# A change to a kernel

A Trainium2 kernel in Tile for eight cores. Each change is traced through the code before it is run; then its result is given, and at the end why.

## The inputs

From the reference program:

~~~python
D_MODEL = 1024
BATCH = 1
SEQ = 1024
DEPTH = 1
GRID_W = 64
CTX_LEN = 256
HEAD_DIM = 64
NA_HEADS = 8
NA_WIDTH = NA_HEADS * HEAD_DIM
NA_WIN_H = 8
NA_WIN_W = 16
HY_WIDTH = D_MODEL // 2
HY_ORDER = 2
HY_SHORT = 3
HY_EMB = 33
HY_BANDS = (HY_EMB - 1) // 2
HY_FFN = 64
HY_FAST_DECAY = 0.3
HY_SLOW_DECAY = 1.5
HY_TARGET = 1e-2
HY_FILTER_SCALE = 0.008
HY_PROJ = (HY_ORDER + 1) * HY_WIDTH
FFN_HIDDEN = -(-(8 * D_MODEL) // (3 * 256)) * 256
N_MOD = 6
ROPE_THETA = 10000.0
RMS_EPS = 1e-6
NEG_INF = -1e30
IN_SPLITS = (NA_WIDTH, 2 * NA_WIDTH, 3 * NA_WIDTH, 3 * NA_WIDTH + HY_WIDTH,
             3 * NA_WIDTH + 2 * HY_WIDTH, 3 * NA_WIDTH + HY_PROJ, 3 * NA_WIDTH + HY_PROJ + D_MODEL)
IN_WIDTH = 3 * NA_WIDTH + HY_PROJ + 2 * D_MODEL
kernel_name = 'hybrid_na_hyena_dit_block'
_drawn_inputs = setup_float32
def setup_float32(seed: int = 0) -> dict:
    key = jax.random.key(0)
    ks = jax.random.split(key, 32)
    f32 = jnp.float32
    def nrm(k, shape, scale):
        return jax.random.normal(k, shape, f32) * scale
    return {
        'x': nrm(ks[0], (BATCH, SEQ, D_MODEL), 1.0),
        'c': nrm(ks[1], (BATCH, D_MODEL), 1.0),
        'ctx': nrm(ks[2], (BATCH, CTX_LEN, D_MODEL), 1.0),
        'c_ctx': nrm(ks[3], (D_MODEL,), 1.0),
        'w_ada': nrm(ks[4], (DEPTH, D_MODEL, N_MOD * D_MODEL), D_MODEL ** -0.5),
        'b_ada': nrm(ks[5], (DEPTH, N_MOD * D_MODEL), 0.02),
        'norm1_g': 1.0 + nrm(ks[6], (DEPTH, D_MODEL), 0.02),
        'norm2_g': 1.0 + nrm(ks[7], (DEPTH, D_MODEL), 0.02),
        'w_in': nrm(ks[8], (DEPTH, D_MODEL, IN_WIDTH), D_MODEL ** -0.5),
        'na_rpb': nrm(ks[9], (DEPTH, NA_HEADS, 2 * NA_WIN_H - 1, 2 * NA_WIN_W - 1), 0.1),
        'hy_conv_w': nrm(ks[10], (DEPTH, HY_SHORT, HY_PROJ), HY_SHORT ** -0.5),
        'hy_conv_b': nrm(ks[11], (DEPTH, HY_PROJ), 0.02),
        'hy_ffn_w1': nrm(ks[12], (DEPTH, HY_EMB, HY_FFN), HY_EMB ** -0.5),
        'hy_ffn_b1': nrm(ks[13], (DEPTH, HY_FFN), 0.1),
        'hy_ffn_w2': nrm(ks[14], (DEPTH, HY_FFN, HY_FFN), HY_FFN ** -0.5),
        'hy_ffn_b2': nrm(ks[15], (DEPTH, HY_FFN), 0.1),
        'hy_sin_freq': 1.0 + nrm(ks[16], (DEPTH, HY_FFN), 0.05),
        'hy_ffn_w3': nrm(ks[17], (DEPTH, HY_FFN, 2 * HY_ORDER * HY_WIDTH), HY_FILTER_SCALE),
        'hy_bias': nrm(ks[18], (DEPTH, HY_ORDER, HY_WIDTH), 0.2),
        'w_na_o': nrm(ks[19], (DEPTH, NA_WIDTH, D_MODEL), NA_WIDTH ** -0.5),
        'w_hy_o': nrm(ks[20], (DEPTH, HY_WIDTH, D_MODEL), HY_WIDTH ** -0.5),
        'w_out': nrm(ks[21], (DEPTH, D_MODEL, D_MODEL), D_MODEL ** -0.5),
        'ffn_w1': nrm(ks[22], (DEPTH, D_MODEL, FFN_HIDDEN), D_MODEL ** -0.5),
        'ffn_w3': nrm(ks[23], (DEPTH, D_MODEL, FFN_HIDDEN), D_MODEL ** -0.5),
        'ffn_w2': nrm(ks[24], (DEPTH, FFN_HIDDEN, D_MODEL), FFN_HIDDEN ** -0.5),
        'final_g': 1.0 + nrm(ks[25], (D_MODEL,), 0.02),
    }
def setup_float32(seed=0):
    import zlib
    import numpy as np
    out = dict(_drawn_inputs(seed))
    spreads = {}
    factors = {'norm1_g': 3.081, 'norm2_g': 6.051, 'na_rpb': 8.0, 'final_g': 2.835}
    for name, (base, spread) in spreads.items():
        noise = np.random.default_rng([zlib.crc32(name.encode()), seed]).standard_normal(out[name].shape)
        drawn = base * np.exp(spread * noise) if base else spread * noise
        out[name] = __import__('jax').numpy.asarray(drawn.astype(out[name].dtype))
    for name, factor in factors.items():
        out[name] = (out[name] * factor).astype(out[name].dtype)
    return out
def setup_inputs():
    return {k: jnp.asarray(v).astype(jnp.bfloat16) for k, v in setup_float32(0).items()}
~~~

## The kernel

This version passes the check below.

~~~python
import math
import numpy as np
import ml_dtypes
import concourse.bass as bass
from concourse.libnrt import PhysicalAddress, get_dma_mask_from_physical, logical_to_physical_core_id
from concourse import mybir
F32 = mybir.dt.float32
BF = mybir.dt.bfloat16
ACT = mybir.ActivationFunctionType
ALU = mybir.AluOpType
AX = mybir.AxisListType
NEG = -1e30
NRING = 15
NR2 = 4
GROUPS = [list(range(8))]
COLWIN = (0, 8, 24, 32)
def input_shard_spec():
    return {
        "na_rpb": (None, ("core_a", "core_b", "hbm"), None, None),
        "hy_bias": (None, None, ("core_a", "core_b", "hbm")),
        "w_ada": (None, None, ("core_a", "core_b", "hbm")),
        "b_ada": (None, ("core_a", "core_b", "hbm")),
    }
def _bf(a):
    return np.ascontiguousarray(np.asarray(a, np.float32)).astype(ml_dtypes.bfloat16)
def _constants():
    out = {}
    ident = np.eye(128, dtype=np.float32)
    selqI = np.zeros((128, 64), np.float32)
    selqP = np.zeros((128, 64), np.float32)
    selkI = np.zeros((128, 64), np.float32)
    selkP = np.zeros((128, 64), np.float32)
    for d in range(64):
        selqI[d, d] = 0.125
        selkI[64 + d, d] = 1.0
        if d % 32 < 16:
            s, v = d + 16, -1.0
        else:
            s, v = d - 16, 1.0
        selqP[s, d] = 0.125 * v
        selkP[64 + s, d] = v
    out["sel"] = _bf(np.concatenate([ident, selqI, selqP, selkI, selkP], 1))
    t = np.arange(1024)
    inv = 10000.0 ** (-np.arange(16, dtype=np.float64) / 16)
    rows, cols = t // 64, t % 64
    ang = np.zeros((64, 1024))
    for d in range(64):
        pos = rows if d < 32 else cols
        ang[d] = pos * inv[d % 16]
    cs = np.concatenate([np.cos(ang), np.sin(ang)], 1)
    out["rope"] = np.concatenate([cs, cs], 0).astype(np.float32)
    augq = np.zeros((16, 1024), np.float32)
    order = t.reshape(2, 8, 4, 16)[:, ::-1].transpose(0, 2, 1, 3).reshape(-1)
    augq[rows[order], t] = 1.0
    start = np.clip(np.arange(16) - 4, 0, 8)
    augk = np.full((16, 1024), NEG, np.float32)
    for r in range(16):
        augk[r, (rows >= start[r]) & (rows < start[r] + 8)] = 0.0
    out["aug"] = _bf(np.concatenate([augq, augk], 1))
    out["neg"] = _bf(np.full((64, 736), NEG, np.float32))
    L = 1024
    tl = np.linspace(0.0, 1.0, L)
    w = 2.0 * math.pi * np.arange(L) / L
    bands = np.linspace(1e-4, 15, 16)
    z = np.concatenate([tl[:, None], np.cos(bands * w[:, None]), np.sin(-bands * w[:, None])], 1)
    zf = z.T.astype(np.float32)
    zh = zf.astype(ml_dtypes.bfloat16).astype(np.float32)
    out["z"] = _bf(np.concatenate([zh, zf - zh], 0))
    mn, mx = math.log(1e-2) / 1.5, math.log(1e-2) / 0.3
    deltas = np.abs(np.linspace(mn, mx, 512))
    decay = np.exp(-tl[:, None] * deltas) / 1024.0
    p = np.arange(128)[:, None]
    tile = np.arange(8)[None, :]
    tt = 256 * (tile % 4) + 2 * p + tile // 4
    out["decay"] = np.ascontiguousarray(decay[tt].reshape(128, 8, 8, 64).transpose(2, 0, 1, 3)).reshape(8, 128, 512).astype(np.float32)
    s = np.arange(512)
    f = np.arange(512)
    we = np.pi / 2048 * np.outer(2 * s, 2 * f + 1)
    wo = np.pi / 2048 * np.outer(2 * s + 1, 2 * f + 1)
    def blk(m):
        return m.reshape(4, 128, 512).transpose(1, 0, 2)
    ff = np.stack([blk(np.cos(we)), blk(np.sin(we)), blk(np.cos(wo)), blk(np.sin(wo))], 1)
    out["ff"] = _bf(ff.reshape(128, 4 * 4 * 512))
    fi = np.stack([blk(np.cos(we).T), blk(np.sin(we).T)], 1)
    out["fi"] = _bf(fi.reshape(128, 2 * 4 * 512))
    return out
def kernel(tc, ins, outs):
    nc = tc.nc
    out = outs[0]
    C = {k: nc.inline_tensor(v, name="cst_" + k) for k, v in _constants().items()}
    pid = nc.sync.partition_id()
    from contextlib import ExitStack
    W = {k: ins[k] for k in ins}
    w_in = W["w_in"][0].rearrange("(k p) n -> p k n", p=128)
    w_ada = W["w_ada"][0].rearrange("(k p) n -> p k n", p=128)
    es = ExitStack()
    s1p = ExitStack()
    per = es.enter_context(tc.sbuf_pool(name="per", bufs=1))
    wt = es.enter_context(tc.sbuf_pool(name="wt", bufs=NRING))
    ps1 = s1p.enter_context(tc.sbuf_pool(name="ps1", bufs=1))
    def wslot(shape, name, dt=BF):
        return wt.tile(shape, dt, name=name, tag="w")
    dr = es.enter_context(tc.tile_pool(name="dr", bufs=1, space=bass.MemoryType.DRAM))
    def P(shape, dt, name, pool=per, **k):
        return pool.tile(shape, dt, name=name, **k)
    s1 = ExitStack()
    sL0 = ExitStack()
    sA = sL0.enter_context(tc.sbuf_pool(name="sE", bufs=1))
    def dup(ap, n):
        return bass.AP(ap.tensor, ap.offset, [[0, n]] + [list(a) for a in ap.ap])
    ET = mybir.EngineType
    ms_ctx = ExitStack()
    ms_ctx.enter_context(tc.manual_schedule(engines={ET.PE, ET.Activation, ET.DVE, ET.Pool, ET.SP}))
    crow = P([16, 128], BF, "crow", ps1)
    nc.scalar.dma_start(out=crow[0:8, :], in_=W["c"][0].rearrange("(k p) -> k p", p=128))
    nc.scalar.dma_start(out=crow[8:16, :], in_=W["c_ctx"].rearrange("(k p) -> k p", p=128))
    xhs = [wslot([128, 4, 1024], "xh") for _ in range(2)]
    xt = [xhs[i // 4][:, i % 4] for i in range(8)]
    xd = W["x"][0].rearrange("(t p) d -> p t d", p=128)
    def load_x(h):
        nc.sync.dma_start(out=xhs[h // 2][:, 2 * (h % 2):2 * (h % 2) + 2], in_=xd[:, 2 * h:2 * h + 2])
    sel = P([128, 384], BF, "sel")
    nc.sync.dma_start(out=sel[:], in_=C["sel"][:, :])
    load_x(0)
    zt = P([66, 1024], BF, "zt", sA)
    nc.sync.dma_start(out=zt[:], in_=C["z"][:, :])
    load_x(1)
    wads = []
    for h in range(2):
        wads.append(wslot([128, 4, 768], "wad"))
        nc.sync.dma_start(out=wads[h][:], in_=w_ada[:, 4 * h:4 * h + 4, :])
    ident = sel[:, 0:128]
    selqI, selqP = sel[:, 128:192], sel[:, 192:256]
    selkI, selkP = sel[:, 256:320], sel[:, 320:384]
    wqk = wslot([128, 8, 6, 64], "wqk")
    wv = w_in[:, :, 0:3072].rearrange("p k (s n) -> p k s n", s=6)
    for sl in range(6):
        nc.sync.dma_start(out=wqk[:, :, sl, :], in_=wv[:, :, sl, bass.ds(pid * 64, 64)])
    frow = P([3, 128], BF, "frow", ps1)
    for i, nm in enumerate(("hy_sin_freq", "hy_ffn_b1", "hy_ffn_b2")):
        nc.gpsimd.dma_start(out=frow[i:i + 1, :].rearrange("a (g c) -> a g c", g=2), in_=W[nm][0:1, :].unsqueeze(1).to_broadcast([1, 2, 64]))
    w1b = P([66, 64], BF, "w1b", sA)
    nc.gpsimd.dma_start(out=w1b[:], in_=dup(W["hy_ffn_w1"][0], 2))
    w2b = P([128, 64], BF, "w2b", sA)
    nc.gpsimd.dma_start(out=w2b[:], in_=dup(W["hy_ffn_w2"][0], 2))
    bad = P([12, 128], BF, "bad", ps1)
    nc.gpsimd.dma_start(out=bad[:], in_=dup(W["b_ada"][0].rearrange("(b p) -> b p", p=128), 2))
    rows = P([24, 128], BF, "rows", ps1)
    for i, nm in enumerate(("norm1_g", "norm2_g")):
        nc.gpsimd.dma_start(out=rows[8 * i:8 * i + 8, :], in_=W[nm][0].rearrange("(k p) -> k p", p=128))
    nc.gpsimd.dma_start(out=rows[16:24, :], in_=W["final_g"].rearrange("(k p) -> k p", p=128))
    t1d = dr.tile([64, 736], BF, name="t1d")
    nc.gpsimd.dma_start(out=t1d[:], in_=C["neg"][:, :])
    hyb = P([1, 128], BF, "hyb", sA)
    nc.gpsimd.dma_start(out=hyb[:], in_=W["hy_bias"].rearrange("a b c -> a (b c)"))
    mh = P([128, 1], F32, "mh")
    nc.vector.memset(mh[:], -0.5)
    psS = s1.enter_context(tc.psum_pool(name="psS", bufs=2))
    psT = s1.enter_context(tc.psum_pool(name="psT", bufs=2))
    psM = s1.enter_context(tc.psum_pool(name="psM", bufs=2))
    alt = [0]
    def M(shape=(128, 512), dt=F32, name="M"):
        return psM.tile(list(shape), dt, name=name, tag="M")
    def T(shape=(128, 512), dt=F32, name="T"):
        return psT.tile(list(shape), dt, name=name, tag="T")
    def E(shape=(128, 512), dt=F32):
        alt[0] ^= 1
        return M(shape, dt) if alt[0] else T(shape, dt)
    warm = psS.tile([128, 1024], F32, name="warm", tag="S")
    def keep_warm(n):
        for i in range(n):
            nc.tensor.matmul(warm[:, 0:384], ident, sel[:], start=True, stop=True)
    junkA = P([128, 1024], BF, "junkA", sA)
    def stat(x_):
        ss = sA.tile([128, 1], F32, name="ss", tag="ss", bufs=12)
        nc.scalar.activation(junkA[:], x_, ACT.Square, accum_out=ss[:])
        ms = sA.tile([128, 1], F32, name="ms", tag="ms", bufs=12)
        nc.gpsimd.tensor_scalar(ms[:], ss[:], 1.0 / 1024, 1e-6, ALU.mult, ALU.add)
        rs = sA.tile([128, 1], F32, name="rs", tag="rs", bufs=12)
        nc.gpsimd.tensor_tensor(out=rs[:], in0=ms[:], in1=mh[:], op=ALU.pow)
        return rs
    hTs = [wslot([128, 8, 512], "hT") for _ in range(2)]
    rss = {}
    def scale(i):
        nc.vector.tensor_scalar(xt[i], xt[i], rss[i][:], None, ALU.mult)
    def trans(i, act=False):
        pT = E([128, 8, 128], BF)
        for k in range(8):
            nc.tensor.transpose(pT[:, k, :], xt[i][:, 128 * k:128 * k + 128], ident)
        o = hTs[i // 4][:, :, 128 * (i % 4):128 * (i % 4) + 128]
        if act:
            nc.scalar.copy(o, pT[:])
        else:
            nc.vector.tensor_copy(o, pT[:])
    idf = P([128, 128], F32, "idf")
    nc.vector.tensor_copy(idf[:], ident)
    keep_warm(4)
    pc0 = T([128, 16], BF)
    nc.tensor.transpose(pc0[:, 0:16], crow[:], ident[0:16, 0:16])
    sil = P([128, 16], F32, "sil")
    nc.scalar.activation(sil[:], pc0[:, 0:16], ACT.Silu)
    silq = P([128, 8, 2, 2], BF, "silq")
    sv = sil[:].rearrange("p (v k) -> p k v", v=2)
    nc.vector.tensor_copy(silq[:, :, 0, :], sv)
    nc.vector.tensor_tensor(out=silq[:, :, 1, :], in0=sv, in1=silq[:, :, 0, :], op=ALU.subtract)
    for i in range(4):
        rss[i] = stat(xt[i])
    pt = T([128, 28], BF)
    vec = P([128, 36], F32, "vec")
    fgc = vec[:, 28:36]
    nc.tensor.transpose(pt[:, 0:3], frow[:], ident[0:3, 0:3])
    nc.vector.tensor_copy(vec[:, 25:28], pt[:, 0:3])
    frq = P([128, 3], F32, "frq", sA)
    nc.vector.tensor_scalar(frq[:, 0:1], vec[:, 25:26], 1.0 / (2 * math.pi), None, ALU.mult)
    for i in range(2):
        nc.vector.tensor_tensor(out=frq[:, 1 + i:2 + i], in0=frq[:, 0:1], in1=vec[:, 26 + i:27 + i], op=ALU.mult)
    scale(0)
    scale(1)
    trans(0)
    p1 = psS.tile([128, 1024], F32, name="p1", tag="S")
    for g in range(2):
        nc.tensor.matmul(p1[64 * g:64 * g + 64, 0:512], w1b[:], zt[:, 512 * g:512 * g + 512], start=True, stop=True)
    MAGIC = 12582912.0
    SC = 6.283185
    def sin_layer(ps, i, name):
        u = P([128, 512], F32, "su", sA)
        nc.vector.tensor_scalar(u[:], ps[:, 0:512], frq[:, 0:1], frq[:, 1 + i:2 + i], ALU.mult, ALU.add)
        r = P([128, 512], F32, "sr", sA)
        nc.vector.tensor_scalar(r[:], u[:], MAGIC, MAGIC, ALU.add, ALU.subtract)
        nc.vector.tensor_tensor(out=u[:], in0=u[:], in1=r[:], op=ALU.subtract)
        h = P([128, 512], BF, name, sA)
        nc.scalar.activation(h[:], u[:], ACT.Sin, scale=SC)
        return h
    scale(2)
    trans(1)
    scale(3)
    trans(2)
    trans(3)
    pm = T([128, 6, 4])
    for b in range(6):
        for k in range(8):
            nc.tensor.matmul(pm[:, b, :], wads[k // 4][:, k % 4, 128 * b:128 * b + 128], silq[:, k].rearrange("p h v -> p (h v)"), start=(k == 0), stop=(k == 7))
    mlo = P([128, 6, 2], F32, "mlo")
    nc.vector.tensor_copy(mlo[:], pm[:, :, 2:4])
    mcol = P([128, 2, 6], F32, "mcol")
    nc.vector.tensor_tensor(out=mcol[:].rearrange("p v b -> p b v"), in0=pm[:, :, 0:2], in1=mlo[:], op=ALU.add)
    pmr = T([12, 128])
    nc.tensor.transpose(pmr[:, 0:128], mcol[:].rearrange("p v b -> p (v b)"), idf[:])
    mr = P([12, 128], F32, "mr", ps1)
    nc.vector.tensor_tensor(out=mr[:], in0=pmr[:, 0:128], in1=bad[:], op=ALU.add)
    for i in (0, 2):
        nc.vector.tensor_copy(xhs[1][0:12, i, 0:1], mr[:, 0:1])
    hid1 = sin_layer(p1, 0, "hid1")
    keep_warm(5)
    mg = P([12, 8, 128], F32, "mg", ps1)
    with tc.collective(replica_groups=GROUPS, shared_outs=[mg[:]], sems=1) as cc:
        inc = cc.remote_dma_broadcast_einops(mg[:], mr[:], remote_sem=cc.sems[0], repeat="R p f -> S p R f")
        cc.wait_inc(cc.sems[0], inc, acquire=[mg[:]])
    load_x(2)
    load_x(3)
    cwr = P([9, 128], BF, "cwr", ps1)
    cw9 = W["hy_conv_w"][0].rearrange("j (g n) -> (j g) n", g=3)
    for g in range(2):
        nc.sync.dma_start(out=cwr[:, 64 * g:64 * g + 64], in_=cw9[:, bass.ds(pid * 64, 64)])
    rope = wslot([128, 2048], "rope", F32)
    nc.sync.dma_start(out=rope[:], in_=C["rope"][:, :])
    call = wslot([128, 2, 1024], "call")
    nc.sync.dma_start(out=call[:], in_=W["ctx"][0].rearrange("(t p) d -> p t d", p=128))
    ctxt = [call[:, t2] for t2 in range(2)]
    xo = P([128, 1024], BF, "xo")
    nc.sync.dma_start(out=xo[:], in_=W["x"][0][bass.ds(pid * 128, 128), :])
    decay = P([128, 8, 64], F32, "decay", sA)
    nc.sync.dma_start(out=decay[:].rearrange("p a c -> p (a c)"), in_=C["decay"][:, :, :][bass.ds(pid, 1)][0])
    w3b = P([128, 4, 64], BF, "w3b", sA)
    w3d = W["hy_ffn_w3"][0].rearrange("h (a c) -> h a c", a=4)
    for g in range(2):
        nc.sync.dma_start(out=w3b[64 * g:64 * g + 64], in_=w3d[:, :, bass.ds(pid * 64, 64)])
    ffs = []
    for g in range(2):
        t_ = wslot([128, 2, 4, 512], "ff")
        nc.sync.dma_start(out=t_[:], in_=C["ff"][:, 4096 * g:4096 * g + 4096].rearrange("p (a b n) -> p a b n", a=2, b=4))
        ffs.append(t_)
    ff = [ffs[0][:, 0], ffs[0][:, 1], ffs[1][:, 0], ffs[1][:, 1]]
    cbb = P([128, 192], BF, "cbb", ps1)
    cbv = W["hy_conv_b"][0:1, :].rearrange("a (g n) -> a g n", g=3)
    nc.sync.dma_start(out=cbb[:].rearrange("p (g c) -> p g c", g=3), in_=cbv[0][:, bass.ds(pid * 64, 64)].partition_broadcast(128))
    q_aug = P([80, 1024], BF, "q_aug", ps1)
    k_aug = P([80, 1024], BF, "k_aug", ps1)
    nc.sync.dma_start(out=q_aug[64:80, :], in_=C["aug"][:, 0:1024])
    nc.sync.dma_start(out=k_aug[64:80, :], in_=C["aug"][:, 1024:2048])
    pt2 = M([128, 24], BF)
    nc.tensor.transpose(pt2[:, 0:24], rows[:], ident[0:24, 0:24])
    nc.vector.tensor_copy(vec[:, 0:16], pt2[:, 0:16])
    nc.vector.tensor_copy(fgc, pt2[:, 16:24])
    pmc = T([128, 8, 12])
    for r in range(8):
        nc.tensor.transpose(pmc[:, r, :], mg[:, r, :], idf[0:12, 0:12])
    modc = P([128, 2, 48], F32, "modc")
    nc.vector.tensor_copy(modc[:].rearrange("p v (i b) -> p i v b", b=6), pmc[:].rearrange("p i (v b) -> p i v b", v=2))
    g1v = vec[:, 0:8]
    aS = P([128, 2, 8], F32, "aS")
    for v in range(2):
        nc.vector.scalar_tensor_tensor(aS[:, v, :], modc[:, v, 8:16], 1.0, g1v, ALU.add, ALU.mult)
    shb = P([128, 2, 8, 2], BF, "shb")
    nc.vector.tensor_copy(shb[:, :, :, 0], modc[:, :, 0:8])
    nc.vector.tensor_tensor(out=shb[:, :, :, 1], in0=modc[:, :, 0:8], in1=shb[:, :, :, 0], op=ALU.subtract)
    wq0 = wqk[:].rearrange("p k s c -> p k (s c)")
    wqs = wslot([128, 8, 384], "wqs")
    for k in range(8):
        if k in (1, 4):
            nc.scalar.activation(wqs[:, k, :], wq0[:, k, :], ACT.Copy, scale=aS[:, 0, k:k + 1])
        else:
            nc.vector.tensor_scalar(wqs[:, k, :], wq0[:, k, :], aS[:, 0, k:k + 1], None, ALU.mult)
    keep_warm(6)
    pbi = T([128, 4, 2])
    for g in range(4):
        for k in range(8):
            wsl = wq0[:, k, 128 * g:128 * g + 128] if g < 3 else wq0[:, k, 64:192]
            nc.tensor.matmul(pbi[:, g, :], wsl, shb[:, g // 3, k, :], start=(k == 0), stop=(k == 7))
    pbc = P([128, 5], F32, "pbc")
    blo = P([128, 4], F32, "blo")
    nc.vector.tensor_copy(blo[:], pbi[:, :, 1])
    nc.vector.tensor_tensor(out=pbc[:, 0:4], in0=pbi[:, :, 0], in1=blo[:], op=ALU.add)
    nc.vector.tensor_scalar(pbc[:, 4:5], pbc[:, 0:1], 0.125, None, ALU.mult)
    a2 = P([128, 8], F32, "a2")
    nc.vector.scalar_tensor_tensor(a2[:], modc[:, 0, 32:40], 1.0, vec[:, 8:16], ALU.add, ALU.mult)
    modd = modc[:, 0, 16:48].rearrange("p (m k) -> p m k", m=4)
    wkc = P([128, 8, 128], BF, "wkc", sA)
    hcT = P([128, 8, 256], BF, "hcT", sA)
    kvc = P([128, 256], BF, "kvc", ps1)
    vc = P([128, 2, 64], BF, "vc", ps1)
    hTo = P([128, 8, 128], BF, "hTo")
    xon = P([128, 1024], BF, "xon", sA)
    kc = kvc[0:64, :]
    def ctx_a():
        for t2 in range(2):
            rss[8 + t2] = stat(ctxt[t2])
        for k in range(8):
            nc.vector.tensor_scalar(wkc[:, k, :], wq0[:, k, 64:192], aS[:, 1, k:k + 1], None, ALU.mult)
    def ctx_b():
        for t2 in range(2):
            nc.vector.tensor_scalar(ctxt[t2], ctxt[t2], rss[8 + t2][:], None, ALU.mult)
    def ctx_c():
        for t2 in range(2):
            pT = E([128, 8, 128], BF)
            for k in range(8):
                nc.tensor.transpose(pT[:, k, :], ctxt[t2][:, 128 * k:128 * k + 128], ident)
            nc.scalar.copy(hcT[:, :, 128 * t2:128 * t2 + 128], pT[:])
    def ctx_d():
        pkc = E([128, 256])
        for k in range(8):
            nc.tensor.matmul(pkc[:, 0:256], wkc[:, k, :], hcT[:, k, :], start=(k == 0), stop=(k == 7))
        nc.scalar.activation(kvc[:], pkc[:, 0:256], ACT.Identity, bias=pbc[:, 3:4])
    def ctx_e():
        pvc = E([128, 2, 64], BF)
        for t2 in range(2):
            nc.tensor.transpose(pvc[:, t2, :], kvc[64:128, 128 * t2:128 * t2 + 128], ident[64:128, 64:128])
        nc.vector.tensor_copy(vc[:], pvc[:])
    def own_a():
        rss[10] = stat(xo[:])
    def own_b():
        nc.vector.tensor_scalar(xon[:], xo[:], rss[10][:], None, ALU.mult)
    def own_c():
        pT = E([128, 8, 128], BF)
        for k in range(8):
            nc.tensor.transpose(pT[:, k, :], xon[:, 128 * k:128 * k + 128], ident)
        nc.scalar.copy(hTo[:], pT[:])
    qraw = P([64, 1024], BF, "qraw", ps1)
    qkc = P([128, 1024], BF, "qkc", ps1)
    qks = P([128, 1024], BF, "qks", ps1)
    upB = P([128, 1032], BF, "upB", ps1)
    upC = P([128, 1032], BF, "upC", ps1)
    dH = P([128, 3, 64], BF, "dH", ps1)
    dX = P([128, 3, 128], BF, "dX", ps1)
    hs = P([128, 8, 128], BF, "hs", sA)
    hm = P([128, 8, 128], BF, "hm", sA)
    for u_ in (upB, upC):
        nc.gpsimd.memset(u_[:, 0:1], 0.0)
        nc.gpsimd.memset(u_[:, 1025:1032], 0.0)
    def conv_taps():
      pt3 = E([128, 9], BF)
      nc.tensor.transpose(pt3[:, 0:9], cwr[:], ident[0:9, 0:9])
      nc.vector.tensor_copy(vec[:, 16:25], pt3[:, 0:9])
      for j in range(3):
        nc.gpsimd.tensor_scalar(dH[64:128, j, :], ident[64:128, 64:128], vec[64:128, 16 + 3 * j:17 + 3 * j], None, ALU.mult)
        for g in range(2):
            hs_ = slice(64 * g, 64 * g + 64)
            nc.gpsimd.tensor_scalar(dX[hs_, j, :], ident[hs_, :], vec[hs_, 17 + g + 3 * j:18 + g + 3 * j], None, ALU.mult)
    hd = P([128, 8, 4, 64], BF, "hd", sA)
    def taps_of(tl):
        par, b = tl // 4, tl % 4
        hf = b // 2
        lo = 256 * (b % 2)
        lhs = hid2[64 * hf:64 * hf + 64, lo:lo + 256].rearrange("h (p two) -> h p two", two=2)[:, :, par]
        ph = E([128, 256])
        nc.tensor.matmul(ph[:, 0:256], lhs, w3b[64 * hf:64 * hf + 64].rearrange("h a c -> h (a c)"), start=True, stop=True)
        nc.vector.tensor_tensor(
            out=hd[:, tl], in0=ph[:, 0:256].rearrange("p (a c) -> p a c", a=4),
            in1=decay[:, tl, :].unsqueeze(1).to_broadcast([128, 4, 64]), op=ALU.mult)
    def bias_rows():
        rp = W["na_rpb"][:, :, :, :]
        for c_lo, c_hi in ((0, 8), (8, 16), (16, 32), (32, 48), (48, 57), (57, 64)):
            n = c_hi - c_lo
            c0 = COLWIN[c_lo // 16]
            st = min(max(c_lo - 8, 0), 48)
            mid = 8 <= c_lo < 57
            src = bass.AP(rp.tensor, rp.offset + st - c_lo + 15, [[31, 15], [0 if mid else -1, n], [1, 16]])
            dst = bass.AP(t1d.tensor, c_lo * 736 + 4 * 32 + st - c0, [[32, 15], [737 if mid else 736, n], [1, 16]])
            nc.gpsimd.dma_start(out=dst, in_=src)
    def proj(n, grp):
        pp = pS[n][0 if grp < 2 else 1][:, 0 if grp else 1, :]
        for k in range(8):
            nc.tensor.matmul(pp, wqs[:, k, 128 * grp:128 * grp + 128], hTs[n][:, k, :], start=(k == 0), stop=(k == 7))
        return pp
    def ev_B(n, pp):
        nc.scalar.activation(upB[:, 1 + 512 * n:513 + 512 * n], pp, ACT.Identity, bias=pbc[:, 1:2])
    def ev_C(n, pp):
        nc.vector.tensor_scalar(upC[:, 1 + 512 * n:513 + 512 * n], pp, pbc[:, 2:3], None, ALU.add)
    def ev_q(n, pp):
        tk = slice(512 * n, 512 * n + 512)
        nc.scalar.activation(qraw[:, tk].rearrange("d (b r c) -> d r b c", b=4, r=8), pp[0:64].rearrange("d (r b c) -> d r b c", b=4, r=8)[:, ::-1], ACT.Identity, bias=pbc[0:64, 4:5], scale=0.125)
        nc.vector.scalar_tensor_tensor(qkc[:, tk], pp, pbc[:, 0:1], rope[:, 512 * n:512 * n + 512], ALU.add, ALU.mult)
        nc.vector.scalar_tensor_tensor(qks[:, tk], pp, pbc[:, 0:1], rope[:, 1024 + 512 * n:1536 + 512 * n], ALU.add, ALU.mult)
    p2 = psS.tile([128, 1024], F32, name="p2", tag="S")
    for g in range(2):
        gs = slice(64 * g, 64 * g + 64)
        nc.tensor.matmul(p2[gs, 0:512], w2b[gs, :], hid1[gs, :], start=True, stop=True)
    pS = {0: [psS.tile([128, 2, 512], F32, name="S", tag="S") for _ in range(2)]}
    for i in (4, 5, 6):
        rss[i] = stat(xt[i])
    hid2 = sin_layer(p2, 1, "hid2")
    pp = proj(0, 1)
    ev_B(0, pp)
    rss[7] = stat(xt[7])
    scale(4)
    scale(5)
    trans(4)
    trans(5)
    scale(6)
    scale(7)
    pp = proj(0, 2)
    trans(6)
    trans(7)
    ev_C(0, pp)
    pp = proj(0, 0)
    ev_q(0, pp)
    bias_rows()
    Bt = P([128, 8, 384], BF, "Bt", ps1)
    for half in range(2):
        for b in range(4):
            d0 = 4 if half == 0 else 0
            src = bass.AP(t1d.tensor, 16 * b * 736 + d0 * 32, [[32, 8], [736, 16], [1, 384]])
            nc.sync.dma_start(out=Bt[:, half * 4 + b, :], in_=src)
    fi = wslot([128, 2, 4, 512], "fi")
    nc.sync.dma_start(out=fi[:], in_=C["fi"][:, :].rearrange("p (a b n) -> p a b n", a=2, b=4))
    pS[1] = [psS.tile([128, 2, 512], F32, name="S", tag="S") for _ in range(2)]
    pp = proj(1, 1)
    ev_B(1, pp)
    ctx_a()
    for tl in (0, 1, 2):
        taps_of(tl)
    pp = proj(1, 2)
    ev_C(1, pp)
    ctx_b()
    own_a()
    conv_taps()
    ctx_c()
    for tl in (3, 4, 5):
        taps_of(tl)
    own_b()
    pp = proj(1, 0)
    for tl in (6, 7):
        taps_of(tl)
    nc.vector.memset(hd[0:1, 0, 2:4, :], 0.0)
    hybs = P([1, 128], F32, "hybs", sA)
    nc.vector.tensor_scalar(hybs[:], hyb[:], 1.0 / 1024, None, ALU.mult)
    nc.vector.tensor_tensor(out=hd[0:1, 0, 0:2, :], in0=hd[0:1, 0, 0:2, :], in1=hybs[:].rearrange("p (a c) -> p a c", a=2), op=ALU.add)
    hdv = hd[:].rearrange("p t (d a) c -> p t d (a c)", d=2)
    ev_q(1, pp)
    nc.vector.tensor_tensor(out=hs[:], in0=hdv[:, :, 0, :], in1=hdv[:, :, 1, :], op=ALU.add)
    nc.vector.tensor_tensor(out=hm[:], in0=hdv[:, :, 0, :], in1=hdv[:, :, 1, :], op=ALU.subtract)
    ctx_d()
    own_c()
    ctx_e()
    vst = P([64, 4, 512], BF, "vst", ps1)
    for cb in range(4):
        nc.gpsimd.tensor_copy(vst[0:64, cb, :].rearrange("d (r c) -> d r c", c=32), upB[0:64, 1:1025].rearrange("d (r c) -> d r c", c=64)[:, :, COLWIN[cb]:COLWIN[cb] + 32])
    ms_ctx.close()
    for k in range(8):
        nc.gpsimd.tensor_scalar(hTo[:, k, :], hTo[:, k, :], aS[:, 0, k:k + 1], modc[:, 0, k:k + 1], ALU.mult, ALU.add)
    yR = P([128, 8, 128], BF, "yR")
    nc.vector.tensor_copy(yR[:, 0, 0:1], qkc[:, 1023:1024])
    gw = []
    for g in range(4):
        t_ = wslot([128, 8, 512], "gw")
        nc.sync.dma_start(out=t_[:], in_=w_in[:, :, 3072 + 512 * g:3584 + 512 * g])
        gw.append(t_)
    wo = []
    for g in range(2):
        t_ = wslot([128, 8, 512], "wo")
        nc.sync.dma_start(out=t_[0:64], in_=W["w_na_o"][0].rearrange("(h p) n -> p h n", p=64)[:, :, 512 * g:512 * g + 512])
        nc.sync.dma_start(out=t_[64:128], in_=W["w_hy_o"][0].rearrange("(h p) n -> p h n", p=64)[:, :, 512 * g:512 * g + 512])
        wo.append(t_)
    wout = []
    for g in range(2):
        t_ = wslot([128, 8, 512], "wout")
        nc.sync.dma_start(out=t_[:], in_=W["w_out"][0].rearrange("(k p) n -> p k n", p=128)[:, :, 512 * g:512 * g + 512])
        wout.append(t_)
    for n in range(2):
        tk = slice(512 * n, 512 * n + 512)
        for dst, sI, sP in ((q_aug, selqI, selqP), (k_aug, selkI, selkP)):
            pr = T([64, 512])
            nc.tensor.matmul(pr[:], sI, qkc[:, tk], start=True, stop=False)
            nc.tensor.matmul(pr[:], sP, qks[:, tk], start=False, stop=True)
            if sI is selqI:
                nc.scalar.copy(dst[0:64, tk].rearrange("d (b r c) -> d r b c", b=4, r=8), pr[:].rearrange("d (r b c) -> d r b c", b=4, r=8)[:, ::-1])
            else:
                nc.scalar.copy(dst[0:64, tk], pr[:])
    zH = P([128, 8, 64], BF, "zH", ps1)
    zX = P([128, 8, 128], BF, "zX", ps1)
    def taps(u_, b, par, j):
        s_ = 256 * b + par + j
        return u_[:, s_:s_ + 256].rearrange("c (p two) -> c p two", two=2)[:, :, 0]
    pC = M([128, 8, 64])
    for tl in range(8):
        for j in range(3):
            nc.tensor.matmul(pC[:, tl, :], taps(upB[64:128], tl % 4, tl // 4, j), dH[64:128, j, :], start=(j == 0), stop=(j == 2))
    nc.vector.tensor_tensor(out=zH[:], in0=pC[:], in1=cbb[:, 0:64].unsqueeze(1).to_broadcast([128, 8, 64]), op=ALU.add)
    for par in range(2):
        pB = M([128, 4, 128])
        for b in range(4):
            for j in range(3):
                nc.tensor.matmul(pB[:, b, :], taps(upC, b, par, j), dX[:, j, :], start=(j == 0), stop=(j == 2))
        nc.vector.tensor_tensor(out=zX[:, 4 * par:4 * par + 4, :], in0=pB[:], in1=cbb[:, 64:192].unsqueeze(1).to_broadcast([128, 4, 128]), op=ALU.add)
    KK = P([128, 2, 2, 2, 4, 64], BF, "KK", ps1)
    for j in range(4):
        pk = E([128, 4, 128])
        for kind, src in enumerate((hs, hm, hs, hm)):
            par = kind // 2
            for b in range(4):
                nc.tensor.matmul(pk[:, kind, :], ff[kind][:, b, 128 * j:128 * j + 128], src[:, par * 4 + b, :], start=(b == 0), stop=(b == 3))
        od = sA.tile([128, 2, 128], F32, name="kod", tag="kod", bufs=2)
        nc.scalar.copy(od[:], pk[:, 2:4, :])
        for o in range(2):
            ev = pk[:, 0:2, 64 * o:64 * o + 64]
            ov = od[:, :, 64 * o:64 * o + 64]
            nc.vector.tensor_tensor(out=KK[:, o, :, 0, j, :], in0=ev, in1=ov, op=ALU.add)
            nc.vector.tensor_tensor(out=KK[:, o, :, 1, j, :], in0=ev, in1=ov, op=ALU.subtract)
    sL0.close()
    sA = s1.enter_context(tc.sbuf_pool(name="sL", bufs=1, reuse_waits="tile"))
    wq = wq0
    pv = T([128, 16, 64], BF)
    for cb in range(4):
        for rc in range(4):
            nc.tensor.transpose(pv[:, cb * 4 + rc, :], vst[0:64, cb, 128 * rc:128 * rc + 128], ident[0:64, 0:64])
    Vw = P([128, 16, 64], BF, "Vw", sA)
    nc.vector.tensor_copy(Vw[:], pv[:])
    yT = P([64, 2, 1024], BF, "yT", sA)
    sg = P([128, 16, 128], BF, "sg")
    def gate(g):
        pg = M([128, 4, 128])
        for c in range(4):
            for k in range(8):
                nc.tensor.matmul(pg[:, c, :], gw[g][:, k, 128 * c:128 * c + 128], hTo[:, k, :], start=(k == 0), stop=(k == 7))
        th = sA.tile([128, 4, 128], BF, name="th", tag="th", bufs=2)
        nc.scalar.activation(th[:], pg[:], ACT.Tanh, scale=0.5)
        nc.vector.tensor_scalar(sg[:, 4 * g:4 * g + 4, :], th[:], 0.5, 0.5, ALU.mult, ALU.add)
    def long_conv(zin, o, name):
        U = P([128, 2, 2, 4, 64], BF, "U", sA)
        fw = P([128, 4, 4, 64], BF, "fw", sA)
        for jj in range(2):
            pf = M([128, 2, 4, 64])
            for j2 in range(2):
                j = 2 * jj + j2
                for kind in range(4):
                    par = kind // 2
                    for b in range(4):
                        nc.tensor.matmul(pf[:, j2, kind, :], ff[kind][:, b, 128 * j:128 * j + 128], zin(par * 4 + b), start=(b == 0), stop=(b == 3))
            nc.scalar.copy(fw[:, :, 2 * jj:2 * jj + 2, :], pf[:].rearrange("p j k c -> p k j c"))
        gate(o)
        nc.vector.tensor_tensor(out=U[:, 0], in0=fw[:, 0:2], in1=fw[:, 2:4], op=ALU.add)
        nc.vector.tensor_tensor(out=U[:, 1], in0=fw[:, 0:2], in1=fw[:, 2:4], op=ALU.subtract)
        Uf = U[:].rearrange("p s k j c -> p s k (j c)")
        PC = P([128, 2, 2, 256], BF, "PC", sA)
        PS = P([128, 2, 2, 256], BF, "PS", sA)
        Kf = KK[:, o].rearrange("p k s j c -> p k s (j c)")
        nc.vector.tensor_tensor(out=PC[:], in0=Uf, in1=Kf[:, 0].unsqueeze(2).to_broadcast([128, 2, 2, 256]), op=ALU.mult)
        nc.vector.tensor_tensor(out=PS[:], in0=Uf, in1=Kf[:, 1].unsqueeze(2).to_broadcast([128, 2, 2, 256]), op=ALU.mult)
        Y = P([128, 2, 2, 256], BF, "Y", sA)
        nc.vector.tensor_tensor(out=Y[:, :, 0, :], in0=PC[:, :, 0, :], in1=PS[:, :, 1, :], op=ALU.subtract)
        nc.vector.tensor_tensor(out=Y[:, :, 1, :], in0=PS[:, :, 0, :], in1=PC[:, :, 1, :], op=ALU.add)
        Z = P([128, 2, 2, 4, 64], BF, "Z", sA)
        Zf = Z[:].rearrange("p s k j c -> p s k (j c)")
        nc.vector.tensor_tensor(out=Zf[:, 0], in0=Y[:, 0], in1=Y[:, 1], op=ALU.add)
        nc.vector.tensor_tensor(out=Zf[:, 1], in0=Y[:, 0], in1=Y[:, 1], op=ALU.subtract)
        py = M([128, 8, 64])
        for par in range(2):
            for b in range(4):
                n = 0
                for k in range(2):
                    mat = fi[:, k] if par == 0 else ff[2 + k]
                    for j in range(4):
                        nc.tensor.matmul(py[:, par * 4 + b, :], mat[:, j, 128 * b:128 * b + 128], Z[:, par, k, j, :], start=(n == 0), stop=(n == 7))
                        n += 1
        return py
    py = long_conv(lambda tl: zH[:, tl, :], 0, "0")
    z1 = P([128, 8, 64], BF, "z1", sA)
    nc.vector.tensor_tensor(out=z1[:], in0=py[:], in1=zX[:, :, 0:64], op=ALU.mult)
    py = long_conv(lambda tl: z1[:, tl, :], 1, "1")
    yh = P([128, 8, 64], BF, "yh", sA)
    nc.vector.tensor_tensor(out=yh[:], in0=py[:], in1=zX[:, :, 64:128], op=ALU.mult)
    pyt = M([64, 8, 128], BF)
    for tl in range(8):
        nc.tensor.transpose(pyt[:, tl, :], yh[:, tl, :], ident)
    yhv = yT[:, 1, :].rearrange("d (b p two) -> d two b p", two=2, p=128)
    for par in range(2):
        eng = nc.vector.tensor_copy if par else nc.scalar.copy
        eng(yhv[:, par], pyt[:, 4 * par:4 * par + 4, :])
    yv = yT[:].rearrange("d a (s t) -> d a s t", s=8)
    with tc.collective(replica_groups=GROUPS, shared_outs=[yR[:]], sems=1) as cc:
        inc = cc.remote_dma_broadcast_einops(yR[64:128], yv[:, 1], remote_sem=cc.sems[0], rearrange="R P S F -> S P R F")
        cc.wait_inc(cc.sems[0], inc, acquire=[yR[64:128]])
    def attn_tile(tile_):
        half, cb = tile_ // 4, tile_ % 4
        def qv(t_, n):
            return t_[0:n, 128 * tile_:128 * tile_ + 128]
        S = psS.tile([128, 1024], F32, name="S", tag="S")
        kv = k_aug[:, :].rearrange("d (r c) -> d r c", c=64)[:, 4 * half:4 * half + 12, COLWIN[cb]:COLWIN[cb] + 32]
        nc.tensor.matmul(S[:, 0:384], qv(q_aug, 80), kv, start=True, stop=False)
        nc.tensor.matmul(S[:, 0:384], ident, Bt[:, tile_, :], start=False, stop=True)
        nc.tensor.matmul(S[:, 384:512], qv(qraw, 64), kc[:, 0:128], start=True, stop=True)
        nc.tensor.matmul(S[:, 512:640], qv(qraw, 64), kc[:, 128:256], start=True, stop=True)
        nm = sA.tile([128, 1], F32, name="nm", tag="nm", bufs=3)
        nc.vector.tensor_reduce(out=nm[:], in_=S[:, 0:640], axis=AX.X, op=ALU.max, negate=True)
        Pt = sA.tile([128, 640], BF, name="Pt", tag="Pt", bufs=2)
        sm = sA.tile([128, 1], F32, name="sm", tag="sm", bufs=3)
        nc.scalar.activation(Pt[:], S[:, 0:640], ACT.Exp, bias=nm[:], accum_out=sm[:])
        ri = sA.tile([128, 1], F32, name="ri", tag="ri", bufs=3)
        nc.vector.reciprocal(ri[:], sm[:])
        nc.vector.tensor_scalar(Pt[:], Pt[:], ri[:], None, ALU.mult)
        pT = T([128, 5, 128], BF)
        for i in range(5):
            nc.tensor.transpose(pT[:, i, :], Pt[:, 128 * i:128 * i + 128], ident)
        PT = sA.tile([128, 5, 128], BF, name="PT", tag="PT", bufs=2)
        if tile_ % 2:
            nc.vector.tensor_copy(PT[:], pT[:])
        else:
            nc.scalar.copy(PT[:], pT[:])
        po = T([64, 128])
        for i in range(5):
            lhs = Vw[:, cb * 4 + half + i, :] if i < 3 else vc[:, i - 3, :]
            nc.tensor.matmul(po[:, 0:128], lhs, PT[:, i, :], start=(i == 0), stop=(i == 4))
        dst = yT[:, 0, :].rearrange("d (r c) -> d r c", c=64)[:, 8 * half:8 * half + 8, 16 * cb:16 * cb + 16]
        return nc.scalar.copy(dst, po[:, 0:128].rearrange("d (r c) -> d r c", c=16)[:, ::-1])
    for tile_ in range(8):
        na_done = attn_tile(tile_)
    def behind(later, earlier):
        tc.add_manual_dep(later.ins, earlier.ins.name, mybir.DependencyInfo(mybir.DependencyClass.Sync, mybir.DependencyReason.DATA), reason="short queues for the exchanges")
    yv = yT[:].rearrange("d a (s t) -> d a s t", s=8)
    with tc.collective(replica_groups=GROUPS, shared_outs=[yR[:]], sems=1) as cc:
        inc = cc.remote_dma_broadcast_einops(yR[0:64], yv[:, 0], remote_sem=cc.sems[0], rearrange="R P S F -> S P R F")
        cc.wait_inc(cc.sems[0], inc, acquire=[yR[0:64]])
    xoT = P([128, 8, 128], BF, "xoT")
    px = M([128, 8, 128], BF)
    for k in range(8):
        nc.tensor.transpose(px[:, k, :], xo[:, 128 * k:128 * k + 128], ident)
    nc.vector.tensor_copy(xoT[:], px[:])
    gate(2)
    gate(3)
    s1.close()
    s1p.close()
    s2 = ExitStack()
    sB = s2.enter_context(tc.sbuf_pool(name="sB", bufs=1, reuse_waits="tile"))
    psB = s2.enter_context(tc.psum_pool(name="psB", bufs=4, reuse_waits="tile"))
    def B(shape=(128, 512), dt=F32, name="B"):
        return psB.tile(list(shape), dt, name=name, tag="B")
    def K(shape=(128, 512), dt=F32, name="K"):
        return psB.tile(list(shape), dt, name=name, tag="K")
    w1c, w3c, w2c = [], [], []
    wt2 = s2.enter_context(tc.sbuf_pool(name="wt2", bufs=NR2, reuse_waits="tile"))
    nsl = [0]
    def ffn_slot(shape, name):
        nsl[0] += 1
        if 6 < nsl[0] <= 6 + NR2:
            return wt2.tile(shape, BF, name=name, tag="w2")
        return wslot(shape, name)
    w1d = W["ffn_w1"][0].rearrange("(k p) n -> p k n", p=128)
    w3d_ = W["ffn_w3"][0].rearrange("(k p) n -> p k n", p=128)
    fl = []
    for g in range(6):
        n = 512 if g < 5 else 256
        for lst, d in ((w1c, w1d), (w3c, w3d_)):
            t_ = ffn_slot([128, 8, n], "wf")
            ld = nc.sync.dma_start(out=t_[:], in_=d[:, :, 512 * g:512 * g + n])
            if 3 <= len(fl) < 6:
                behind(ld, fl[-2])
            elif len(fl) >= 6:
                behind(ld, na_done)
            fl.append(ld)
            lst.append(t_)
    w2d = W["ffn_w2"][0].rearrange("(k p) n -> p k n", p=128)
    for g in range(6):
        n = 4 if g < 5 else 2
        t_ = ffn_slot([128, n, 1024], "w2")
        behind(nc.sync.dma_start(out=t_[:], in_=w2d[:, 4 * g:4 * g + n, :]), na_done)
        w2c.append(t_)
    HV = (slice(0, 64), slice(64, 128))
    def bc(ap, n=64):
        return ap.unsqueeze(2).to_broadcast([128, ap.shape[1], n])
    onem = P([128, 128], BF, "onem", sB)
    nc.vector.memset(onem[:], 1.0 / 1024)
    epst = P([128, 1], F32, "epst", sB)
    nc.vector.memset(epst[:], 1e-6)
    sqj = P([128, 1], F32, "sqj", sB)
    def sqrt_table(after):
        nc.scalar.activation(sqj[:], after, ACT.Sqrt, bias=epst[:], scale=0.0)
    sqrt_table(sg[:, 15, 127:128])
    g2f = P([128, 8], F32, "g2f", sB)
    nc.gpsimd.tensor_tensor(out=g2f[:], in0=modd[:, 3, :], in1=fgc, op=ALU.mult)
    mT = P([128, 8, 128], BF, "mT", sB)
    for g in range(4):
        pa = K([128, 2, 128])
        pb = K([128, 2, 128])
        for c in range(2):
            cs = slice(256 * (g % 2) + 128 * c, 256 * (g % 2) + 128 * c + 128)
            for i in range(8):
                nc.tensor.matmul(pa[:, c, :], wo[g // 2][0:64, i, cs], yR[0:64, i, :], start=(i == 0), stop=(i == 7))
            for i in range(8):
                nc.tensor.matmul(pb[:, c, :], wo[g // 2][64:128, i, cs], yR[64:128, i, :], start=(i == 0), stop=(i == 7))
        ma = sB.tile([128, 2, 128], BF, name="ma", tag="ma", bufs=2)
        mb = sB.tile([128, 2, 128], BF, name="mb", tag="mb", bufs=2)
        nc.vector.tensor_tensor(out=ma[:], in0=pa[:], in1=sg[:, 2 * g:2 * g + 2, :], op=ALU.mult)
        nc.vector.tensor_tensor(out=mb[:], in0=pb[:], in1=sg[:, 8 + 2 * g:10 + 2 * g, :], op=ALU.mult)
        nc.vector.tensor_tensor(out=mT[:, 2 * g:2 * g + 2, :], in0=ma[:], in1=mb[:], op=ALU.add)
    x1T = P([128, 2, 8, 64], F32, "x1T", sB)
    x1f = P([128, 2, 8, 64], F32, "x1f", sB)
    sq = P([128, 2, 8, 64], BF, "sq", sB)
    x1a = P([128, 2, 8, 64], F32, "x1a", sB)
    h2T = P([128, 8, 128], BF, "h2T", sB)
    rb = P([128, 2, 64], F32, "rb", sB)
    for h, hv in enumerate(HV):
        pss = K([128, 64])
        for c in range(8):
            po = B([128, 64])
            for k in range(8):
                nc.tensor.matmul(po[:, 0:64], wout[c // 4][:, k, 128 * (c % 4):128 * (c % 4) + 128], mT[:, k, hv], start=(k == 0), stop=(k == 7))
            nc.vector.scalar_tensor_tensor(x1T[:, h, c, :], po[:, 0:64], modd[:, 0, c:c + 1], xoT[:, c, hv], ALU.mult, ALU.add)
            nc.scalar.activation(sq[:, h, c, :], x1T[:, h, c, :], ACT.Square)
            if c % 4 == 3:
                nc.gpsimd.tensor_tensor(out=x1a[:, h, c - 3:c + 1], in0=x1T[:, h, c - 3:c + 1], in1=bc(a2[:, c - 3:c + 1]), op=ALU.mult)
        for c in range(8):
            nc.tensor.matmul(pss[:, 0:64], onem[:], sq[:, h, c, :], start=(c == 0), stop=(c == 7))
        rd = sB.tile([128, 64], F32, name="rd", tag="rd", bufs=2)
        nc.scalar.activation(rd[:], pss[:, 0:64], ACT.Sqrt, bias=epst[:])
        nc.vector.reciprocal(rb[:, h, :], rd[:])
        for cs in (slice(0, 4), slice(4, 8)):
            xn = sB.tile([128, 4, 64], F32, name="xn", tag="xn", bufs=2)
            nc.vector.tensor_tensor(out=xn[:], in0=x1a[:, h, cs], in1=rb[:, h, :].unsqueeze(1).to_broadcast([128, 4, 64]), op=ALU.mult)
            nc.vector.tensor_tensor(out=h2T[:, cs, hv], in0=xn[:], in1=bc(modd[:, 1, cs]), op=ALU.add)
        nc.gpsimd.tensor_tensor(out=x1f[:, h], in0=x1T[:, h], in1=bc(fgc), op=ALU.mult)
    hidT = P([128, 22, 128], BF, "hidT", sB)
    FULL = (slice(0, 128),)
    pus, pws = {}, {}
    def ffn_mm(g, hv):
        nb = 4 if g < 5 else 2
        if g not in pus:
            pus[g] = K([128, nb, 128])
            pws[g] = K([128, nb, 128])
        for ps, wl in ((pus[g], w1c), (pws[g], w3c)):
            for c in range(nb):
                for k in range(8):
                    nc.tensor.matmul(ps[:, c, hv], wl[g][:, k, 128 * c:128 * c + 128], h2T[:, k, hv], start=(k == 0), stop=(k == 7))
    def ffn_act(g):
        nb = 4 if g < 5 else 2
        sl_ = sB.tile([128, 4, 128], BF, name="sl", tag="sl", bufs=2)
        nc.scalar.activation(sl_[:, 0:nb, :], pus.pop(g)[:], ACT.Silu)
        nc.vector.tensor_tensor(out=hidT[:, 4 * g:4 * g + nb, :], in0=pws.pop(g)[:], in1=sl_[:, 0:nb, :], op=ALU.mult)
    for hv in HV:
        for g in range(2):
            ffn_mm(g, hv)
            if hv is HV[1]:
                ffn_act(g)
    for g in range(2, 6):
        ffn_mm(g, FULL[0])
        ffn_act(g)
    sqrt_table(hidT[:, 21, 127:128])
    ev = [wslot([128, 4, 1024], "ev") for _ in range(2)]
    for e_ in ev:
        nc.gpsimd.memset(e_[:], 0.0)
    od_ = out[0].rearrange("(r h p) d -> h p r d", h=2, p=64)
    def second_half(h, hv):
        pst = B([64, 1])
        ptk = [K([64, 4, 128]), K([64, 4, 128])]
        sq2 = sB.tile([128, 8, 64], BF, name="sq2", tag="sq2", bufs=2)
        xfs = []
        def tr(c):
            nc.tensor.transpose(ptk[c // 4][:, c % 4, :], xfs[c][:], idf[:])
            nc.tensor.matmul(pst[:, 0:1], sq2[:, c, :], onem[:, 0:1], start=(c == 0), stop=(c == 7))
        for c in range(8):
            po = B([128, 64])
            for j in range(22):
                nc.tensor.matmul(po[:, 0:64], w2c[j // 4][:, j % 4, 128 * c:128 * c + 128], hidT[:, j, hv], start=(j == 0), stop=(j == 21))
            x2 = sB.tile([128, 64], F32, name="x2", tag="x2", bufs=3)
            xf = sB.tile([128, 64], F32, name="xf", tag="xf", bufs=3)
            xfs.append(xf)
            nc.vector.scalar_tensor_tensor(x2[:], po[:, 0:64], modd[:, 3, c:c + 1], x1T[:, h, c, :], ALU.mult, ALU.add)
            nc.vector.scalar_tensor_tensor(xf[:], po[:, 0:64], g2f[:, c:c + 1], x1f[:, h, c, :], ALU.mult, ALU.add)
            nc.scalar.activation(sq2[:, c, :], x2[:], ACT.Square)
            if c:
                tr(c - 1)
        tr(7)
        rs3 = sB.tile([64, 1], F32, name="rs3", tag="rs3", bufs=2)
        rd3 = sB.tile([64, 1], F32, name="rd3", tag="rd3", bufs=2)
        nc.scalar.activation(rd3[:], pst[:, 0:1], ACT.Sqrt, bias=epst[0:64])
        nc.vector.reciprocal(rs3[:], rd3[:])
        y = P([64, 1024], BF, "y%d" % h, sB)
        nc.scalar.activation(y[:, 0:512], ptk[0][:].rearrange("p a b -> p (a b)"), ACT.Copy, scale=rs3[:])
        nc.vector.tensor_scalar(y[:, 512:1024], ptk[1][:].rearrange("p a b -> p (a b)"), rs3[:], None, ALU.mult)
        return y
    def send(cc, h, hv, y):
        evs = [ev[0][hv], ev[1][hv]]
        for arm in tc.SwitchCoreId([mybir.EngineType.Pool], n=256):
            me = arm.logical % 8
            dst = PhysicalAddress.from_phys(logical_to_physical_core_id(arm.logical - me, arm.node_id_4), node_id=arm.node_id_4)
            assert dst.rid == arm.pa.rid
            if me:
                cc.remote_dma(ev[me // 4][hv, me % 4, :], y[:], remote_sem=cc.sems[h], pid=dst.pnc, routing_id=dst.rid,
                              dma_engine_mask=get_dma_mask_from_physical(arm.pa.phys, dst.phys))
            else:
                if h == 0:
                    cc.wait_entry_barrier(synchronizes=[])
                tot = 0
                for r in range(1, 8):
                    src = logical_to_physical_core_id(arm.logical + r, arm.node_id_4)
                    tot += get_dma_mask_from_physical(src, arm.pa.phys).bit_count()
                cc.wait_inc(cc.sems[h], tot, acquire=evs)
    ys = [second_half(h, hv) for h, hv in enumerate(HV)]
    with tc.collective(replica_groups=GROUPS, shared_outs=[ev[0][:], ev[1][:]], sems=2) as cc:
        for h, hv in enumerate(HV):
            send(cc, h, hv, ys[h])
    for h, hv in enumerate(HV):
        nc.scalar.dma_start(out=od_[h, :, 0, :], in_=ys[h][:])
        nc.sync.dma_start(out=od_[h, :, 1:4], in_=ev[0][hv, 1:4])
        nc.sync.dma_start(out=od_[h, :, 4:8], in_=ev[1][hv])
    s2.close()
    es.close()
~~~

## The check

Each version is built for the chip and then run in the instruction-level simulator with its race detector on. The run must end, and the outputs must be finite and agree with the reference within bounds. A version can fail by a data race, a semaphore race, a deadlock, NaN or inf, wrong values, a read of memory that it has not written, or a refusal by the build. The simulator fills memory that was never written with NaN and refuses most reads of bytes that still belong to an earlier tile. Tile gives a tile its slot at its first write; tiles of one tag take their slots in the order in which the code first writes them, while other ready work may be reordered; a deadlock over slots is found when the kernel is built. The race detector takes semaphore waits and drains, with what follows from them, as order. Queue order serves between TensorE's matmuls and transposes, except in the row-tile case below; on another engine it does not order a compute instruction's write after an earlier compute instruction's read, whatever the distance. It also counts as data races, when nothing orders them, two engines on one PSUM bank and 32-partition quadrant, reads included; two matmuls from different row tiles of one tiling mode into one bank and quadrant; and two Pool instructions in which different Q7 cores both read or both write the same 16 partitions, the cores being counted from each operand's start partition. A wait on an engine's compute instruction covers its earlier compute instructions. Most reads of SBUF or PSUM bytes last written under another tensor's name are refused, padding included.

## Change 1, to the kernel above

~~~diff
--- before.py
+++ after.py
@@ -149,8 +149,6 @@
     for i, nm in enumerate(("norm1_g", "norm2_g")):
         nc.gpsimd.dma_start(out=rows[8 * i:8 * i + 8, :], in_=W[nm][0].rearrange("(k p) -> k p", p=128))
     nc.gpsimd.dma_start(out=rows[16:24, :], in_=W["final_g"].rearrange("(k p) -> k p", p=128))
-    t1d = dr.tile([64, 736], BF, name="t1d")
-    nc.gpsimd.dma_start(out=t1d[:], in_=C["neg"][:, :])
     hyb = P([1, 128], BF, "hyb", sA)
     nc.gpsimd.dma_start(out=hyb[:], in_=W["hy_bias"].rearrange("a b c -> a (b c)"))
     mh = P([128, 1], F32, "mh")
@@ -235,7 +233,6 @@
     trans(1)
     scale(3)
     trans(2)
-    trans(3)
     pm = T([128, 6, 4])
     for b in range(6):
         for k in range(8):
@@ -250,8 +247,11 @@
     nc.vector.tensor_tensor(out=mr[:], in0=pmr[:, 0:128], in1=bad[:], op=ALU.add)
     for i in (0, 2):
         nc.vector.tensor_copy(xhs[1][0:12, i, 0:1], mr[:, 0:1])
+    trans(3)
     hid1 = sin_layer(p1, 0, "hid1")
-    keep_warm(5)
+    keep_warm(3)
+    t1d = dr.tile([64, 736], BF, name="t1d")
+    nc.gpsimd.dma_start(out=t1d[:], in_=C["neg"][:, :])
     mg = P([12, 8, 128], F32, "mg", ps1)
     with tc.collective(replica_groups=GROUPS, shared_outs=[mg[:]], sems=1) as cc:
         inc = cc.remote_dma_broadcast_einops(mg[:], mr[:], remote_sem=cc.sems[0], repeat="R p f -> S p R f")
@@ -421,27 +421,26 @@
         nc.scalar.activation(qraw[:, tk].rearrange("d (b r c) -> d r b c", b=4, r=8), pp[0:64].rearrange("d (r b c) -> d r b c", b=4, r=8)[:, ::-1], ACT.Identity, bias=pbc[0:64, 4:5], scale=0.125)
         nc.vector.scalar_tensor_tensor(qkc[:, tk], pp, pbc[:, 0:1], rope[:, 512 * n:512 * n + 512], ALU.add, ALU.mult)
         nc.vector.scalar_tensor_tensor(qks[:, tk], pp, pbc[:, 0:1], rope[:, 1024 + 512 * n:1536 + 512 * n], ALU.add, ALU.mult)
-    p2 = psS.tile([128, 1024], F32, name="p2", tag="S")
+    p2 = M()
     for g in range(2):
         gs = slice(64 * g, 64 * g + 64)
         nc.tensor.matmul(p2[gs, 0:512], w2b[gs, :], hid1[gs, :], start=True, stop=True)
     pS = {0: [psS.tile([128, 2, 512], F32, name="S", tag="S") for _ in range(2)]}
-    for i in (4, 5, 6):
+    for i in (4, 5, 6, 7):
         rss[i] = stat(xt[i])
-    hid2 = sin_layer(p2, 1, "hid2")
     pp = proj(0, 1)
     ev_B(0, pp)
-    rss[7] = stat(xt[7])
     scale(4)
     scale(5)
     trans(4)
+    scale(6)
     trans(5)
-    scale(6)
     scale(7)
     pp = proj(0, 2)
     trans(6)
     trans(7)
     ev_C(0, pp)
+    hid2 = sin_layer(p2, 1, "hid2")
     pp = proj(0, 0)
     ev_q(0, pp)
     bias_rows()
@@ -464,13 +463,13 @@
     ctx_b()
     own_a()
     conv_taps()
-    ctx_c()
     for tl in (3, 4, 5):
         taps_of(tl)
-    own_b()
     pp = proj(1, 0)
+    ctx_c()
     for tl in (6, 7):
         taps_of(tl)
+    own_b()
     nc.vector.memset(hd[0:1, 0, 2:4, :], 0.0)
     hybs = P([1, 128], F32, "hybs", sA)
     nc.vector.tensor_scalar(hybs[:], hyb[:], 1.0 / 1024, None, ALU.mult)
~~~

### Trace

1. The diff, hunk by hunk.
 - Hunk 1 removes the `t1d` DRAM tile and its `C["neg"]` fill from the early gpsimd DMAs.
 - Hunk 2 takes `trans(3)` from in front of `pm` (tag T).
 - Hunk 3 puts `trans(3)` after the `mr` and `xhs[1]` copies, cuts `keep_warm(5)` to 3, and places the `t1d` fill before the first collective.
 - Hunk 4 makes `p2` an M tile (one bank, was tag S), gathers `stat(7)` with 4 to 6, moves `scale(6)` before `trans(5)`, and moves the `hid2` sine layer after `ev_C(0, pp)`.
 - Hunk 5 puts `ctx_c` after `proj(1, 0)` and `own_b` after taps 6 and 7.

2. Is `t1d` filled before use? The fill `nc.gpsimd.dma_start(out=t1d[:], ...)` still precedes `bias_rows()`, which overwrites parts of it, and the `Bt` loads on SP, which read it. All name `t1d`, so Tile tracks write-after-write and read-after-write and places the semaphore waits. The Trainium skill's DMA page says a shared queue orders no two DMAs' data; here tracked completion waits give the order. The fill waits for nothing on other engines, so the collective behind it on Pool cannot be held for ever.

3. Tag T around `trans(3)`. E alternates: trans 0 M, 1 T, 2 M, 3 T; parity is kept because no other E call is crossed. The T order is now pc0, pt, trans1, pm, pmr, trans3, pmc. When trans3 needs a slot, pm has been read by the `mlo` and `mcol` operations and pmr by `mr`, all earlier on VectorE. `xt[3]` lies in `xhs[0]`, already scaled, while `load_x(2)` fills `xhs[1]`. `hTs[0]` is complete before `proj(0, 1)`.

4. `p2` in one bank. The shape is [128, 512] F32, 2 KiB, exactly one bank. The matmuls write `p2[gs, 0:512]` from rows `gs`: row tile 0 to partitions 0–63, row tile 64 to partitions 64–127. They are different quadrants, so no row-tile collision arises. `sin_layer` reads `ps[:, 0:512]`, the whole tile and nothing beyond.

5. Does the longer-lived `p2` starve tag M (two slots)? `pt2` is freed early. Next come p2, trans4 (M), trans5 (T), trans6 (M), trans7 (T). VectorE releases p2 only in the `su` operation, after `ev_C`, and that follows the copies of trans6 and trans7. If trans6 had to take p2's slot, PE would wait on VectorE and VectorE on trans6: a deadlock. Must slots rotate strictly?

6. Test of step 5 on unchanged code in `second_half`: tag B has four slots. First writes run po0, po1, pst, po2, po3, po4, po5, and pst lives until `tr(7)`, which needs po7. Strict rotation would give po5 the slot of pst and block for ever, yet this code passes. Slots therefore come from those free. Trans6 takes trans4's slot, freed by trans4's copy, which precedes scale(7) on VectorE. The cycle does not exist.

7. Tag S without p2: warm, p1, then S0 and S1 of `pS[0]`. Warm ends at `keep_warm(6)`; p1 ends with hid1's first operation. Both precede `proj(0, 1)`. `pS[1]` waits for `ev_B`, `ev_C` and `ev_q` of n=0, none of which needs later PE work.

8. The moved `hid2`. `su` and `sr` have one slot each; the second use waits for the ScalarE Sin of hid1, long issued. ScalarE then does ev_B, hid2's Sin, ev_q. The first reader is `taps_of(0)`, after `proj(1, 1)`, and the Python name is bound by then.

9. Stats and scales. Eleven `stat` calls use tags of 12 slots. `scale(6)` and `scale(7)` follow `rss[6]` and `rss[7]`, and each precedes its own transpose. `junkA` is written only by ScalarE under Tile's tracking.

10. Hunk 5. `ctx_c` reads `ctxt` scaled by `ctx_b`, earlier. `hcT` is read only in `ctx_d`, later. `xon` is written by `own_b` before `own_c`. E tiles for taps 3–5, ctx_c, taps 6–7 are emptied by VectorE or ScalarE operations that wait only for earlier PE work; `ev_q(1)` comes after them on both engines. No cycle forms.

11. Weighing: the arithmetic and operands are unchanged, and no tracked dependency is lost. The riskiest new access is the long-held `p2` in tag M, closed by trans4's `nc.vector.tensor_copy(o, pT[:])` freeing the other slot before trans6. The forecast is a pass.

Verdict before the run: it passes the check (chance of passing: 90 in 100).

### Result

The version passed the check.

## Why change 1 passed

A near version deadlocked:

~~~text
concourse.bass_interp.DeadlockException: Deadlock detected!
Tile S_460 (needed by I-518, InstMatmult from kernel.py::413) is waiting for a slot of tag 'S' (without tag= or offset=, a tile's tag is its name) of pool 'psS' (bufs=2); all of that tag's slots are held by S_459, p2_456.
Tile wo_755 (needed by I-756, InstDMACopy from kernel.py::500) is waiting for a slot of tag 'w' of pool 'wt' (bufs=15); all of that tag's slots are held by call_341, ff_350, ff_352, fi_580, gw_744, gw_746, gw_748, gw_750, hT_163, hT_164, rope_339, wo_752, wqk_127, wqs_381, xh_116.
If the tiles on a line above must be live at the same time, raise bufs= for their tag or give some of them another tag.
[cut]
~~~

From that version to this one:

~~~diff
--- before.py
+++ after.py
@@ -422,5 +422,5 @@
         nc.vector.scalar_tensor_tensor(qkc[:, tk], pp, pbc[:, 0:1], rope[:, 512 * n:512 * n + 512], ALU.add, ALU.mult)
         nc.vector.scalar_tensor_tensor(qks[:, tk], pp, pbc[:, 0:1], rope[:, 1024 + 512 * n:1536 + 512 * n], ALU.add, ALU.mult)
-    p2 = psS.tile([128, 1024], F32, name="p2", tag="S")
+    p2 = M()
     for g in range(2):
         gs = slice(64 * g, 64 * g + 64)
~~~

The place most likely to break is the lifetime of `p2`. Change 1 moves `hid2 = sin_layer(p2, 1, "hid2")`, whose first VectorE operation is the reader that frees `p2`, from before `proj(0, 1)` to after `ev_C(0, pp)`. `pS[0]` needs two tiles of tag S, which has two slots, and `ev_C` reads the second of them, written by `proj(0, 2)`.

In the near version `p2` still came from `psS` with tag S. The message shows the cycle: `S_460` waits for a slot, held by `S_459` and `p2_456`. `S_459` is likely the tile of `proj(0, 1)` and `S_460` that of `proj(0, 2)`. `p2` is freed only after `ev_C`, which needs `S_460`. The kernel before the change avoided this because `hid2` was computed ahead of both projections.

`p2 = M()` is the only line that differs, and it leaves both S slots to `pS[0]`. In tag M, `p2` and the transpose tiles of `trans(4)` and `trans(6)` share two slots. The copy `nc.vector.tensor_copy(o, pT[:])` of `trans(4)` frees one before `trans(6)` writes, so `p2` can stay. The second line of the message, about `wo_755`, is likely a consequence of the halted schedule.

On a chip. No chip run of this version is shown, and a pass in the simulator leaves that open.

The trace in hindsight. The forecast was right. Steps 5 to 7 decided it: `p2` outlives `trans(4)` and `trans(6)` in tag M, a freed slot need not be the oldest, and tag S is left to `warm`, `p1` and `pS` until the tiles of `attn_tile`. The result settles the doubt of step 5 about strict rotation.

Step 3 holds: `trans(0)` is the first E call and `alt[0] ^= 1` makes it M, so the order it gives for tag T is right. Step 7 says that the waits of `pS[1]` need no "later PE work" but does not name the cycle that tag S would have formed.

To carry over. When a change moves the last reader of a PSUM tile later, list the tiles of its tag first written in between, and check whether the moved reader waits on one that needs the slot it would free.
